# A change to a kernel

A Trainium2 kernel in raw Bass. Each change is traced through the code before it is run; then its result is given, and at the end why.

## The inputs

From the reference program:

~~~python
D_MODEL = 1024
BATCH = 1
SEQ = 256
DEPTH = 1
N_MIXERS = 3
CONF_CONV_WIDTH = 31
POOL_WINDOWS = (2, 4, 8, 16)
POOL_GROUPS = len(POOL_WINDOWS)
POOL_GROUP_DIM = D_MODEL // POOL_GROUPS
SHORT_CONV_WIDTH = 3
FFN_CONV_WIDTH = 3
D_FF = 2816
RMS_EPS = 1e-6
LN_EPS = 1e-5
N_A = (DEPTH + N_MIXERS - 1) // N_MIXERS
N_B = (DEPTH + N_MIXERS - 2) // N_MIXERS
N_C = (DEPTH + N_MIXERS - 3) // N_MIXERS
DEPTH_2 = 2
CHUNK = 64
N_MEM = 256
HEAD_DIM = 64
MIX_WIDTH = (D_MODEL * 3) // 4
N_MIX_HEADS = MIX_WIDTH // HEAD_DIM
MEM_WIDTH = D_MODEL - MIX_WIDTH
N_MEM_HEADS = MEM_WIDTH // HEAD_DIM
DECAY_LORA = 64
AAA_LORA = 64
GATE_LORA = 128
Q_BLOCK = 128
N_MIXERS_2 = 2
N_RWKV = (DEPTH_2 + 1) // 2
N_SB = DEPTH_2 // 2
ALPHA = (2 * DEPTH_2) ** 0.25
BETA = (8 * DEPTH_2) ** -0.25
LNX_EPS = 64e-5
RWKV_SHIFT = 3 * MIX_WIDTH + DECAY_LORA + AAA_LORA + GATE_LORA
RWKV_IN = RWKV_SHIFT + MEM_WIDTH
SB_IN = 3 * MIX_WIDTH + MEM_WIDTH
_drawn_inputs = setup_inputs
def setup_inputs(seed=0):
    out = dict(first_inputs(seed))
    for name, value in second_inputs(seed + 1).items():
        if name != "x":
            out[name + "_2"] = value
    return out
def setup_inputs(seed=0):
    import zlib
    import numpy as np
    out = dict(_drawn_inputs(seed))
    spreads = {}
    factors = {'norm_pre_mix': 3.3,
     'norm_post_mix': 3.123,
     'norm_post_ffn': 3.879,
     'a_pw1_b': 7.69,
     'a_dw_b': 4.049,
     'a_ln_g': 2.985,
     'a_ln_b': 8.0,
     'a_pw2_b': 5.195,
     'f_dw_b': 6.976,
     'rwkv_w_up_2': 8.0,
     'rwkv_k_k_2': 4.919,
     'rwkv_k_a_2': 2.982,
     'rwkv_lnx_g_2': 8.0,
     'rwkv_lnx_b_2': 8.0}
    for name, (base, spread) in spreads.items():
        noise = np.random.default_rng([zlib.crc32(name.encode()), seed]).standard_normal(out[name].shape)
        drawn = base * np.exp(spread * noise) if base else spread * noise
        out[name] = __import__('jax').numpy.asarray(drawn.astype(out[name].dtype))
    for name, factor in factors.items():
        out[name] = (out[name] * factor).astype(out[name].dtype)
    return out
~~~

## The kernel

This version passes the check below. Parts that the changes do not touch are left out, as marked.

~~~python
import math
from contextlib import ExitStack
import concourse.bass as bass
from concourse import mybir
F32 = mybir.dt.float32
F32R = mybir.dt.float32r
ALU = mybir.AluOpType
ACT = mybir.ActivationFunctionType
AX_X = mybir.AxisListType.X
P = 128
SEQ, D, DFF = 256, 1024, 2816
NT = SEQ // P
# ... lines 13 to 18 left out
C = 768
MT6 = C // P
HD = 64
NH, NMH = C // HD, 4
# ... lines 23 to 33 left out
WIDE = DEEP * P
# ... lines 35 to 41 left out
        self.sem, self.total, self.count, self.todo = sem, 0, {}, []
# ... lines 43 to 48 left out
    def up(self, name):
        assert self.todo and self.todo[0] == name, (self.todo[:1], name)
        self.todo.pop(0)
        return self.sem
    def at(self, name):
        return self.count[name]
class Steps:
    def __init__(self, sem):
        self.sem, self.n = sem, 0
# ... lines 58 to 64 left out
class Ring:
# ... lines 66 to 81 left out
    def split_hi(self, act, g):
        act.wait_ge(self.loaded[g % 2], self.load_no[g])
        if g >= 2:
            act.wait_ge(self.used, g - 1)
        w = slice(0, self.width[g])
        act.activation(self.parts[:, g % 2, 0, w], self.raw[:, g % 2, w], ACT.Copy).then_inc(self.hi_done, 1)
# ... lines 88 to 98 left out
def mm3(pe, out, lhs, rhs, start, stop):
    pe.matmul(out, lhs[0], rhs[0], start=start, stop=False)
    pe.matmul(out, lhs[0], rhs[1], start=False, stop=False)
    return pe.matmul(out, lhs[1], rhs[0], start=False, stop=stop)
def param_table():
# ... lines 104 to 113 left out
    table += [(n, C, whole(f"rwkv_{n}_2")) for n in ("w0", "a0", "k_k", "k_a", "r_k", "lnx_g", "lnx_b")]
    first, at = {}, 0
# ... lines 116 to 121 left out
    def up(name, w, cols):
        first[name] = len(ring_a)
        v = w.rearrange("(k p) n -> p k n", p=P)
        for ranges in cols:
            at, dmas = 0, []
            for a, b in ranges:
                dmas.append(((at, at + KD * (b - a)), ("p (k n) -> p k n", {"k": KD}), v[:, :, a:b]))
                at += KD * (b - a)
            ring_a.append(dmas)
# ... lines 131 to 164 left out
def build_program(nc, A, out):
    with ExitStack() as ctx:
# ... lines 167 to 193 left out
        ps = ctx.enter_context(nc.psum_tensor("ps", [P, 8, 512], F32))
# ... lines 195 to 234 left out
        pe_out, pe_in = signal("pe_out"), signal("pe_in")
        act_out, dve_out = signal("act_out"), signal("dve_out")
        pool_out = signal("pool_out")
# ... lines 238 to 422 left out
        def first_block():
# ... lines 424 to 532 left out
            with nc.Block() as block:
# ... lines 534 to 577 left out
                def _(pool):
# ... lines 579 to 594 left out
                    for h in range(2):
                        pool_steps.step(pool, pool.memset(head_ones[h * HD:(h + 1) * HD, h * HD:(h + 1) * HD], 1.0))
                    constants_at.append(pool_steps.n)
                    pool.wait_ge(rest_loaded, 16)
                    for j in range(KD):
# ... lines 600 to 604 left out
                        pool.tensor_tensor(taps[j % 2], mask32.unsqueeze(1).to_broadcast([P, TAPS, QUAD]),
                                           weights.unsqueeze(2).to_broadcast([P, TAPS, QUAD]),
# ... lines 607 to 619 left out
                def _(act):
# ... lines 621 to 624 left out
                    def split_pw2(act, c):
# ... lines 626 to 628 left out
                        for half, done_ in ((slice(0, D), w2_hi), (slice(D, ACH), ring_a.hi_done)):
                            act.activation(ring_a.parts[:, g % 2, 0, half], ring_a.raw[:, g % 2, half],
# ... lines 631 to 642 left out
                    for u in range(4):
                        for i in unit_chunks(u):
                            mod_take(act, i)
                        if u in (0, 3):
                            ring_a.split_hi(act, g_pw1 + u)
# ... lines 648 to 654 left out
                        if u:
                            ring_a.split_hi(act, g_pw1 + u if u < 3 else g_cols)
# ... lines 657 to 673 left out
                    ring_a.split_hi(act, g_cols + 1)
                    SPLIT_AT = {0: [g_cols + 2], 1: [g_cols + 3], 2: [g_cols + 4], 4: [g_cols + 5],
                                6: [g_mem], 7: [g_mem + 1]}
                    for j in range(KD):
                        for i in unit_chunks(UNIT_AT[j]):
                            mod_take(act, i)
                        for g in SPLIT_AT.get(j, ()):
                            ring_a.split_hi(act, g)
# ... lines 682 to 897 left out
                def _(dve):
# ... lines 899 to 901 left out
                    def pw2_lo(c, h):
                        g, half = g_pw2 + c, slice(h * D, (h + 1) * D)
                        dve.wait_ge(ring_a.hi_done if h else w2_hi, g + 1 if h else c + 1)
                        dve.tensor_tensor(ring_a.parts[:, g % 2, 1, half], ring_a.raw[:, g % 2, half],
                                          ring_a.parts[:, g % 2, 0, half].bitcast(F32), ALU.subtract)\
# ... lines 907 to 917 left out
                    def last_low(n):
                        half = slice(n * 2 * WIDE, (n + 1) * 2 * WIDE)
                        dve.wait_ge(ring_a.hi_done, g_pw1 + 4)
                        return dve.tensor_tensor(ring_a.parts[:, 1, 1, half], ring_a.raw[:, 1, half],
                                                 ring_a.parts[:, 1, 0, half].bitcast(F32), ALU.subtract)
# ... lines 923 to 954 left out
                    for j in range(KD):
                        for g in SPLIT_AT.get(j, ()):
# ... lines 957 to 969 left out
                    def normal(q):
# ... lines 971 to 973 left out
                        dve.tensor_tensor(conv[:, pair], conv[:, pair],
                                          rstd.unsqueeze(1).to_broadcast([P, 2, SEQ]), ALU.mult).then_inc(normal_done, 1)
# ... lines 976 to 1057 left out
        def ffn_stage(name, conv, norm, hand, next_a, next_b, take):
# ... lines 1059 to 1087 left out
            def _(sp):
# ... lines 1089 to 1095 left out
                with sp.Fori(1, BODY) as j:
                    for q in range(2):
                        sp.wait_ge(ring_a.lo_done, j * 2 + (sa + q - 1))
                        for half in range(2):
                            sp.dma_start(a_raw[:, q, half * BCH:(half + 1) * BCH].rearrange("p (k n) -> p k n", k=KD),
                                         src[half][:, :, bass.ds(j * 256 + q * P, P)])\
# ... lines 1102 to 1141 left out
            def first_splits(act, dve):
                if act is not None:
                    if conv:
                        act.activation(a_parts[:, 0, 0, BCH:], a_raw[:, 0, BCH:], ACT.Copy).then_inc(ring_a.hi_done, 1)
                    ring_a.split_hi(act, ga + 1)
                    ring_b.split_hi(act, gb)
                    ring_b.split_hi(act, gb + 1)
                else:
# ... lines 1150 to 1157 left out
                    if conv or got_norm is not None:
                        dve.wait_ge(ring_a.hi_done, ga + 2)
                        for half, sem_ in ((slice(0, BCH), half_lo), (slice(BCH, ACH), ring_a.lo_done)):
                            dve.tensor_tensor(a_parts[:, 1, 1, half], a_raw[:, 1, half], a_parts[:, 1, 0, half].bitcast(F32),
# ... lines 1162 to 1167 left out
            def tile_in(act, q, j):
# ... lines 1169 to 1173 left out
                if conv:
                    for buf, src, half in ((cg, gate, 0), (cu, up, NF)):
                        w = col_at("f_dw_w", 2 * 2 * NF + half + q, j)
                        b = col_at("f_dw_b", half + q, j)
# ... lines 1178 to 1192 left out
            def tile_conv(dve, q, j):
# ... lines 1194 to 1196 left out
                for back in (1, 2):
                    for buf, src, half in ((cg, gate, 0), (cu, up, NF)):
                        w = col_at("f_dw_w", (2 - back) * 2 * NF + half + q, j)
                        if back == 2:
                            dve.wait_ge(f_step, j * (2 * per) + (n + (1 if half == 0 else 2)))
# ... lines 1202 to 1315 left out
            def _(act):
# ... lines 1317 to 1329 left out
                if conv:
# ... lines 1331 to 1341 left out
                    ring_a.split_hi(act, next_a)
# ... lines 1343 to 1346 left out
                else:
# ... lines 1348 to 1351 left out
                    if not last:
                        ring_a.split_hi(act, next_a)
# ... lines 1354 to 1388 left out
            def _(dve):
# ... lines 1390 to 1398 left out
                def residual(op, slot, j):
                    w = bass.ds(j * RES_STEP + -RES_STEP, RES_STEP)
                    row = rows_all[:, slot, w].unsqueeze(1).to_broadcast([P, NT, RES_STEP])
# ... lines 1402 to 1500 left out
        def mem_scores_pe(pe, mqT):
            pe.wait_ge(mem_act.sem, mem_act.at("queries"))
            for h in range(NMH):
                r = slice((h % 2) * HD, (h % 2) * HD + HD)
# ... lines 1505 to 1516 left out
        def mem_out_pe(pe, probsT):
            pe.wait_ge(mem_act.sem, mem_act.at("probsT"))
            pe.wait_ge(mem_dve.sem, mem_dve.at("probsT"))
            for h in range(NMH):
                for m in range(2):
                    ins = pe.matmul(ps[(h % 2) * HD:(h % 2) * HD + HD, 6 + h // 2, 0:SEQ],
                                    memv[:, m, h * HD:(h + 1) * HD], probsT[:, 2 * h + m, :],
# ... lines 1524 to 1540 left out
        def mem_probs_dve(dve, probs):
            dve.wait_ge(mem_act.sem, mem_act.at("exp"))
            dve_steps.step(dve, dve.reciprocal(inv, total))
            dve.tensor_tensor(probs, probs, inv.unsqueeze(2).to_broadcast([P, MEM_N, NMEM]),
# ... lines 1545 to 1558 left out
        def rwkv_stages(take):
            z, mqT, lora, g_up, SIG, CUM, Av, KK, BON = carve(
                (20, SEQ), (2, SEQ), (C,), (C,), (MT6, SEQ), (MT6, SEQ), (MT6, SEQ), (MT6, SEQ), (MT6, SEQ))
            R, K, V = (z[:, MT6 * i:MT6 * (i + 1)] for i in range(3))
            low, lowg = z[:, 18], z[:, 19]
            used = (20 + 2) * SEQ + 2 * C + 5 * MT6 * SEQ
            reset_at = []
            reset = gate_m[:, C:D]
            mk = rows_all[:].rearrange("p a n -> p (a n)")[:, 0:16 * P].rearrange("p (m n) -> p m n", n=P)
            level_mask = [mk[:, l] for l in range(6)]
            pair_mask, below, upto = mk[:, 6], mk[:, 7], mk[:, 8]
# ... lines 1570 to 1598 left out
            def _(sp):
                for g in range(g0 + 2, g0 + 12 + 2):
                    ring_a.load(sp, g)
                    if g == g0 + 2:
                        sp.dma_start(lora[0:HD], A["rwkv_w_up_2"][0]).then_inc(lora_loaded, 16)
                        sp.dma_start(lora[HD:P], A["rwkv_a_up_2"][0]).then_inc(lora_loaded, 16)
                        sp.dma_start(g_up, A["rwkv_g_up_2"][0]).then_inc(lora_loaded, 16)
            @block.gpsimd
            def _(pool):
# ... lines 1608 to 1616 left out
                for l in range(6):
                    b = 1 << l
                    view = level_mask[l].rearrange("p (B h w) -> p B h w", h=2, w=b)[:, :, 1]
# ... lines 1620 to 1626 left out
                for m, base in ((below, -1), (upto, 0)):
# ... lines 1628 to 1631 left out
                for h in range(2):
                    r = slice(h * HD, (h + 1) * HD)
                    if h:
                        pool_steps.step(pool, pool.tensor_copy(mk[r, 0:9, 0:HD], mk[r, 0:9, HD:P]))
                    pool_steps.step(pool, pool.tensor_copy(mk[r, 9, 0:HD], ident[r, r]))
            @block.tensor
            def _(pe):
# ... lines 1639 to 1665 left out
                low_rank(slice(0, HD), "decay")
                project(3)
                pe.wait_ge(norm_act.sem, norm_act.at("decay"))
                low_rank(slice(HD, P), "rate")
# ... lines 1670 to 1672 left out
                for t in range(NT):
                    for m in range(MT6):
                        at = t * NH + 2 * m
                        ins = pe.matmul(ps[:, 4, at:at + 2], BON[:, m, t * P:(t + 1) * P], head_ones[:, 0:P:HD],
# ... lines 1677 to 1700 left out
            def _(act):
                def take_out(c):
                    ring_a.wait_used(act, g0 + c)
                    if c == queries:
                        act.activation(mqT, chunk_bank(c), ACT.Copy, scale=HD ** -0.5)\
# ... lines 1706 to 1709 left out
                def next_hi(c):
                    ring_a.split_hi(act, g0 + c)
# ... lines 1712 to 1722 left out
                act.activation(low[0:HD], low[0:HD], ACT.Tanh).then_inc(norm_act.up("low"), 1)
# ... lines 1724 to 1736 left out
                for m in range(MT6):
                    ins = act.activation(BON[:, m], K[:, m], ACT.Square, scale=col("k_k", m))
# ... lines 1739 to 1744 left out
                act.activation(wide.rearrange("p t m (h d) -> p (t m h) d", h=2),
                               norm_inv.unsqueeze(2).to_broadcast([P, NT * NH, HD]), ACT.Copy)\
# ... lines 1747 to 1771 left out
            def _(dve):
# ... lines 1773 to 1813 left out
                for m in range(MT6):
                    ins = dve.scalar_tensor_tensor(key[:, m], K[:, m], col("k_k", m), sum_of[m], ALU.mult, ALU.mult)
# ... lines 1816 to 1818 left out
                dve.tensor_tensor(K, K, BON, ALU.mult).then_inc(norm_dve.up("k"), 1)
# ... lines 1820 to 1837 left out
                for m in range(MT6):
                    ins = dve.scalar_tensor_tensor(BON[:, m], R[:, m], col("r_k", m), K[:, m], ALU.mult, ALU.mult)
                ins.then_inc(norm_dve.up("rk"), 1)
                dve.wait_ge(norm_dve.sem, norm_dve.at("rk"))
                dve.tensor_tensor(K, K, Winv, ALU.mult).then_inc(norm_dve.up("kb"), 1)
                dve.wait_ge(norm_act.sem, norm_act.at("W"))
                dve.tensor_tensor(R, R, CUM, ALU.mult).then_inc(norm_dve.up("rw"), 1)
# ... lines 1845 to 1850 left out
            pairs = [mk[:, i, 0:HD] for i in range(10)]
            return (R, K, V, SIG, Av, BON, CUM, KK, lowg, g_up, w_end, pairs[0:6], *pairs[6:10], used)
        def rwkv_core(R, K, V, Q, BB, BON, CUM, KK, lowg, g_up, w_end, level_mask, pair_mask, below, upto, ident2,
# ... lines 1854 to 1864 left out
            H6 = MT6
            Vt, Qt = (CUM.rearrange("p m t -> p (m t)")[:, i * C:(i + 1) * C] for i in range(2))
            Kt, Bt = (KK.rearrange("p m t -> p (m t)")[:, i * C:(i + 1) * C] for i in range(2))
            tok = (Vt, Qt, Kt, Bt)
# ... lines 1869 to 1872 left out
            free = 20 * SEQ
            LkV, S = piece(free, 2, H6, HD), piece(free + C, H6, HD)
            Z, LT, M0, M1, U, SQ = (piece(used + i * C, 2, H6, HD) for i in range(6))
            M = (M0, M1)
            O = piece(used + 6 * C, MT6, 2, HD)
            assert used + 7 * C <= arena_words and C + H6 * HD <= 2 * SEQ + C
            Dm = gate_m[:, 0:C].rearrange("p (a b c) -> p a b c", a=2, b=H6)
            DT = gate_f[:, 0:C].rearrange("p (a b c) -> p a b c", a=2, b=H6)
            A1 = Z
            Oh = O.rearrange("p m a d -> p (m a) d")
            hs = [small[:, 64 + 12 * i:76 + 12 * i] for i in range(4)]
            half = [slice(0, HD), slice(HD, P)]
            twos, sixes = (ps[:, b:b + 2, :].rearrange("p b n -> p (b n)") for b in (0, 6))
            def turned_pair(i):
                b = 2 if i == 3 else 6
# ... lines 1888 to 1893 stand in the diff
                return slice(T * P + c * CHUNK, T * P + (c + 1) * CHUNK)
            def head(mm, p):
                return slice((2 * mm + p) * HD, (2 * mm + p + 1) * HD)
            def first_chunk(T, c):
                return T == 0 and c == 0
            def last_chunk(T, c):
                return T == NT - 1 and c == 1
# ... lines 1901 to 1911 stand in the diff
                    pe_names += both(("Z", l), T) + (both("LkV", T) if l == 1 else [("tr", T, TURN_AT[l])] if l in TURN_AT else [])
                    act_names += both(("Z", l), T) + (both("LkV", T) if l == 1 else [("tok", T, TURN_AT[l])] if l in TURN_AT else [])
# ... lines 1914 to 1920 stand in the diff
                        dve_names += {1: [("cen", 0)], 2: [("var", 0)], 3: [("inv", 0), ("normal", 0)]}.get(l, [])
                pe_names += [e for n in ("A1", "U0", "Lrk", "Lrb") for e in both(n, T)] + [("G", T)]
                act_names += both("A1", T) + both("U0", T) + [("G", T)] + ([("hi", 0)] if T else [])
                dve_names += [("y", 0), ("yg", 0)] if T else []
                dve_names += [(n, T, p) for p in range(2) for n in ("Lrk", "Lrb")] + ([("lo", 0)] if T else [])
                for c in range(2):
                    if not first_chunk(T, c):
                        pe_names += both(("U", c), T) + both(("RS", c), T)
                        act_names += both(("RS", c), T)
                        dve_names += both(("U", c), T)
                    if not last_chunk(T, c):
                        pe_names += [(("S", c), T)]
                        dve_names += ([] if first_chunk(T, c) else [(("S1", c), T)]) + [(("S", c), T)]
                pe_names += both("O", T)
                dve_names += both("O", T)
            pe_names += [("nt", 1)]
            act_names += [("sq", 1), ("std", 1), ("ln", 1, 0), ("ln", 1, 1), ("hi", 1, 0), ("hi", 1, 1)]
            dve_names += [(n, 1) for n in ("sum", "mean", "cen", "var", "inv", "normal")]
            dve_names += [(n, 1, g) for g in range(2) for n in ("y", "yg")] + [("lo", 1, g) for g in range(2)]
            pe_out.events(pe_names)
            act_out.events(act_names)
            dve_out.events(dve_names)
            pool_out.events(pool_names)
            def split_hi(act, c):
                act.wait_ge(ring_a.loaded[(gw + c) % 2], ring_a.load_no[gw + c])
                if c >= 3:
                    act.wait_ge(ring_a.used, gw + c - 2)
                act.activation(parts_of(c, 0), a_raw[:, (gw + c) % 2], ACT.Copy).then_inc(ring_a.hi_done, 1)
# ... lines 1949 to 1953 left out
            def _(sp):
                for g in range(gw + 2, gw + 5):
                    ring_a.load(sp, g)
                sp.wait_ge(dve_out.sem, dve_out.at(("Lrb", 1, 1)))
                sp.wait_ge(pool_out.sem, pool_out.at((("M", 5), 1, 1)))
# ... lines 1959 to 1961 left out
            @block.tensor
            def _(pe):
                def norm_turn(T):
                    two = sixes
                    pe.wait_ge(dve_out.sem, dve_out.at(("normal", T)))
                    for m in range(MT6):
                        ins = pe.transpose(two[:, m * P:(m + 1) * P], O[:, m], ident[:])
                    ins.then_inc(pe_out.up(("nt", T)), 1)
                def tokens_turned(T, i):
                    two = turned_pair(i)
# ... lines 1972 to 2000 stand in the diff
                    for l in LV:
# ... lines 2002 to 2015 stand in the diff
                            if l < 5:
                                pe.wait_ge(act_out.sem, act_out.at(("LkV", T, 1) if l == 2 else ("tok", T, 1)))
                            tokens_turned(T, TURN_AT[l])
                        if T and l == 4:
                            pe.wait_ge(act_out.sem, act_out.at(("tok", T, 2)))
                            norm_turn(0)
                        for p in range(2):
# ... lines 2023 to 2046 stand in the diff
                                        start=True, stop=True)
# ... lines 2048 to 2055 stand in the diff
                                              Vt[half[c], head(mm, p)], start=mm == 0, stop=False,
                                              skip_group_check=True)
                    for p in range(2):
                        for mm in range(H6):
                            for c in range(2):
                                pe.matmul(bank(3 + 2 * p)[half[c], mm], M0[half[c], p, mm], Vt[half[c], head(mm, p)],
                                          start=mm == 0, stop=False, skip_group_check=True)
                    for c in range(2):
                        if not first_chunk(T, c):
                            pe.wait_ge(act_out.sem, act_out.at(("U0", T, 1)))
                            pe.wait_ge(dve_out.sem, dve_out.at((("S", 0), T) if c else (("S", 1), T - 1)))
                            for mm in range(H6):
                                for p in range(2):
                                    ins = pe.matmul(bank(6 + p)[half[c], mm], A1[half[p], c, mm], S[half[p], mm, :],
                                                    start=True, stop=True)
                                    if mm == H6 - 1:
                                        ins.then_inc(pe_out.up((("U", c), T, p)), 1)
                            pe.wait_ge(act_out.sem, act_out.at((("RS", 0), T, 1) if c and T else ("G", T)))
                            for mm in range(H6):
                                for p in range(2):
                                    ins = pe.matmul(bank(p)[half[c], mm], R[half[p], mm, chunk(T, c)],
                                                    S[half[p], mm, :], start=True, stop=True)
                                    if mm == H6 - 1:
                                        ins.then_inc(pe_out.up((("RS", c), T, p)), 1)
                        if not last_chunk(T, c):
                            if first_chunk(T, c):
                                pe.wait_ge(act_out.sem, act_out.at(("U0", T, 1)))
                            else:
                                pe.wait_ge(dve_out.sem, dve_out.at((("U", c), T, 1)))
                            for mm in range(H6):
                                for p in range(2):
                                    ins = pe.matmul(bank(2 + 2 * c)[half[p], mm], Bt[half[c], head(mm, p)],
                                                    U[half[c], p, mm], start=False, stop=True,
                                                    skip_group_check=True)
                            ins.then_inc(pe_out.up((("S", c), T)), 1)
                    pe.wait_ge(dve_out.sem, dve_out.at((("U", 1), T, 1)))
                    for p in range(2):
                        for mm in range(H6):
                            for c in range(2):
                                ins = pe.matmul(bank(3 + 2 * p)[half[c], mm], M1[half[c], p, mm], U[half[c], p, mm],
# ... lines 2096 to 2114 left out
                down(1, BLOCKS[2:]).then_inc(ring_a.used, 1)
                pe.wait_ge(dve_out.sem, dve_out.at(("lo", 1, 1)))
                down(2, BLOCKS[2:3])
                ring_a.wait_split(pe, gw + 3)
                for one in BLOCKS[:3]:
                    down(3, [one]).then_inc(acc_done, 1)
                down(2, BLOCKS[3:]).then_inc(ring_a.used, 1)
                turn_tokens(pe, hand, 0)
                down(3, BLOCKS[3:]).then_inc(ring_a.used, 1)
                keep_busy(pe, 14)
            @block.scalar
# ... lines 2126 to 2132 stand in the diff
                                   ACT.Square).then_inc(act_out.up(("sq", T)), 1)
                def std(T):
                    act.wait_ge(dve_out.sem, dve_out.at(("var", T)))
                    act.activation(hs[2], hs[1], ACT.Sqrt, bias=eps[:, 2:3], scale=1.0 / HD)\
                        .then_inc(act_out.up(("std", T)), 1)
                def affine_out(T, ms, done=None):
                    act.wait_ge(pe_out.sem, pe_out.at(("nt", T)))
                    for m in ms:
                        ins = act.activation(V[:, m, half_of[T]], sixes[:, m * P:(m + 1) * P], ACT.Identity,
                                             bias=col("lnx_b", m), scale=col("lnx_g", m))
                    if done:
                        ins.then_inc(act_out.up(done), 1)
                mem_hi_act(act)
                for T in range(NT):
                    for p in range(2):
                        act.wait_ge(pe_out.sem, pe_out.at(("LbT", T, p)))
                        if T:
                            act.wait_ge(pool_out.sem, pool_out.at((("M", 5), 0, p)))
                        act.activation(LT[:, p], bank(p), ACT.Copy).then_inc(act_out.up(("LT", T, p)), 1)
                    token_side(T, 0)
                    for l in LV:
                        for p in range(2):
                            act.wait_ge(pe_out.sem, pe_out.at((("Z", l), T, p)))
                            act.activation(Z[:, p], bank(p), ACT.Copy).then_inc(act_out.up((("Z", l), T, p)), 1)
                        if l == 1:
                            for p in range(2):
                                act.wait_ge(pe_out.sem, pe_out.at(("LkV", T, p)))
                                act.activation(LkV[:, p], bank(6 + p), ACT.Copy)\
# ... lines 2161 to 2168 stand in the diff
                            std(0)
                        elif T and l == 4:
                            affine_out(0, range(TRI))
                        elif T and l == 5:
                            affine_out(0, range(TRI, MT6), ("ln", 0))
                    for c in range(2):
                        act.wait_ge(pe_out.sem, pe_out.at(("A1", T, c)))
                        act.activation(A1[:, c], bank(c), ACT.Copy).then_inc(act_out.up(("A1", T, c)), 1)
                    for p in range(2):
                        act.wait_ge(pe_out.sem, pe_out.at(("U0", T, p)))
                        act.activation(U[:, p], bank(6 + p), ACT.Copy).then_inc(act_out.up(("U0", T, p)), 1)
                    act.wait_ge(pe_out.sem, pe_out.at(("G", T)))
                    act.activation(K[:, :, half_of[T]], twos[:, 0:C].rearrange("p (m t) -> p m t", m=MT6), ACT.Copy)\
                        .then_inc(act_out.up(("G", T)), 1)
                    if T:
                        act.wait_ge(dve_out.sem, dve_out.at(("yg", 0)))
# ... lines 2185 to 2191 stand in the diff
                                act.wait_ge(pe_out.sem, pe_out.at((("RS", c), T, p)))
                                if T == 0:
# ... lines 2194 to 2199 stand in the diff
                    affine_out(1, range(TRI * g, TRI * g + TRI), ("ln", 1, g))
                for g in range(2):
                    ms = slice(TRI * g, TRI * g + TRI)
                    act.wait_ge(dve_out.sem, dve_out.at(("yg", 1, g)))
                    act.activation(actT[:, 0, ms, half_of[1]], V[:, ms, half_of[1]], ACT.Copy)\
                        .then_inc(act_out.up(("hi", 1, g)), 1)
                split_hi(act, 3)
                split_hi(act, 4)
                norm_act_side(act, hand, yb, 1.0, norm)
            @block.gpsimd
            def _(pool):
                for T in range(NT):
                    for p in range(2):
# ... lines 2213 to 2221 stand in the diff
                        for p in range(2):
                            if l > 2:
                                pool.wait_ge(pe_out.sem, pe_out.at((("Z", l - 2), T, p)))
                            pool.tensor_tensor(M[l % 2][:, p], LT[:, p], bmask(level_mask[l]),
                                               ALU.mult).then_inc(pool_out.up((("M", l), T, p)), 1)
            @block.vector
            def _(dve):
                wide = lambda s: s.unsqueeze(2).to_broadcast([P, NH, HD])
                def norm_sum(T):
                    dve.wait_ge(dve_out.sem, dve_out.at(("O", T, 1)))
                    dve.tensor_reduce(hs[0], Oh, AX_X, ALU.add).then_inc(dve_out.up(("sum", T)), 1)
                    dve.wait_ge(dve_out.sem, dve_out.at(("sum", T)))
                    dve.tensor_scalar(hs[0], hs[0], 1.0 / HD, None, ALU.mult).then_inc(dve_out.up(("mean", T)), 1)
# ... lines 2235 to 2246 left out
                def gated(ms, T, ln, gate, y, yg):
# ... lines 2248 to 2252 left out
                    dve.tensor_tensor(v, v, K[:, ms, half_of[T]], ALU.mult).then_inc(dve_out.up(yg), 1)
# ... lines 2254 to 2258 left out
                def row_scale(t):
                    dve_steps.step(dve, dve.tensor_tensor(x_tok[:, t], x_tok[:, t], rows[:, 0], ALU.mult))
                def row_shift(t):
                    dve_steps.mark(dve.tensor_tensor(x_tok[:, t], x_tok[:, t], rows[:, 1], ALU.add))
                mem_lo_dve(dve)
                dve.memset(O[0:CHUNK], 0.0).then_inc(dve_out.up("zero"), 1)
                for T in range(NT):
                    for p in range(2):
                        dve.wait_ge(pe_out.sem, pe_out.at(("Lb", T, p)))
                        dve.tensor_tensor(Dm[:, p], bank(2 + p), bmask(pair_mask), ALU.mult)\
                            .then_inc(dve_out.up(("D1", T, p)), 1)
# ... lines 2270 to 2297 stand in the diff
                        elif T and l == 2:
                            norm_var(0)
                        elif T and l == 3:
                            norm_scale(0)
                    if T:
                        gated(slice(0, MT6), 0, ("ln", 0), ("G", 0), ("y", 0), ("yg", 0))
                    for p in range(2):
                        for name, b, dst in (("Lrk", 2, M0), ("Lrb", 4, M1)):
                            dve.wait_ge(pe_out.sem, pe_out.at((name, T, p)))
                            dve.tensor_tensor(dst[:, p], bank(b + p), bmask(upto), ALU.mult)\
                                .then_inc(dve_out.up((name, T, p)), 1)
# ... lines 2309 to 2311 left out
                    for c in range(2):
                        rc = half[c]
                        if not first_chunk(T, c):
                            dve.wait_ge(act_out.sem, act_out.at(("U0", T, 1)))
                            for p in range(2):
                                dve.wait_ge(pe_out.sem, pe_out.at((("U", c), T, p)))
                                dve.tensor_tensor(U[rc, p], U[rc, p], bank(6 + p)[rc], ALU.add)\
                                    .then_inc(dve_out.up((("U", c), T, p)), 1)
                        if not last_chunk(T, c):
                            dve.wait_ge(pe_out.sem, pe_out.at((("S", c), T)))
                            w = w_end[:, :, 2 * T + c:2 * T + c + 1].to_broadcast([P, H6, HD])
                            if first_chunk(T, c):
                                ins = dve.tensor_tensor(S, bank(2), w, ALU.mult)
                            else:
                                dve.tensor_tensor(S, S, bank(2 + 2 * c), ALU.add)\
# ... lines 2327 to 2331 left out
                    for p in range(2):
                        dve.wait_ge(pe_out.sem, pe_out.at(("O", T, p)))
                        dve.tensor_tensor(O[:, :, p], O[:, :, p], bank(3 + 2 * p), ALU.add)\
# ... lines 2335 to 2354 left out
        def stick_stages(take, hand, got_norm):
            W = SEQ + P
            QT, KT, Vt, mqT, sg, kp, later, attT, probs, probsT, mix = carve(
                (MT6, SEQ), (MT6, SEQ), (NT, C), (2, SEQ), (2, 2, W), (2, 2, W), (2, 2, W), (2, 2, W),
# ... lines 2359 to 2367 left out
            bank = lambda c: (c - 1) % 2 if c else 4
# ... lines 2369 to 2380 left out
            pool_out.events([("sg", m) for m in range(MT6)])
# ... lines 2382 to 2391 left out
            def _(pool):
# ... lines 2393 to 2400 left out
                for m in range(MT6):
                    pool.wait_ge(act_out.sem, act_out.at(("sig", m)))
                    diag = sg[:, m % 2, :, P:W]
                    for p in range(2):
                        d = diag[:, p].rearrange("p (a s) -> p a s", a=2)
                        ins = pool.tensor_tensor(d, d, before.unsqueeze(1).to_broadcast([P, 2, P]), ALU.mult)
                    ins.then_inc(pool_out.up(("sg", m)), 1)
            @block.tensor
            def _(pe):
                def project(c, n):
                    g = g0 + c
                    if c == 0 and n == 0:
                        return first_products(pe, got, [ps[:, bank(c), 0:SEQ]], lambda n, k: [
                            ring_a.part(g, s, k * 256, k * 256 + P) for s in range(2)])
                    for k in range(KD):
                        out_ = ps[:, bank(c), n * SEQ:(n + 1) * SEQ]
# ... lines 2417 to 2425 left out
                def scores(m):
# ... lines 2427 to 2429 left out
                    for p in range(2):
                        r = slice(p * HD, p * HD + HD)
# ... lines 2432 to 2445 left out
                def mixed(m):
                    pe.wait_ge(act_out.sem, act_out.at(("attT", m)))
                    pe.wait_ge(act_out.sem, act_out.at(("in", v_at[m // 2])))
                    for p in range(2):
                        r, h = slice(p * HD, p * HD + HD), 2 * m + p
                        v = [Vt[:, t, h * HD:(h + 1) * HD] for t in range(NT)]
# ... lines 2452 to 2527 left out
            def _(act):
                def take_in(c):
                    ring_a.wait_used(act, g0 + c)
                    i = STICK_CHUNKS[c]
                    src = ps[:, bank(c), :].rearrange("p (n t) -> p n t", n=2)
                    dst = (QT[:, 2 * i:2 * i + 2] if i < 3 else KT[:, 2 * i - 6:2 * i - 4] if i < 6
                           else Vt[:, :, (i - 6) * 256:(i - 5) * 256] if i < 9 else mqT)
                    ins = act.activation(dst, src, ACT.Copy, scale=1.0 if 3 <= i < 9 else HD ** -0.5)
# ... lines 2536 to 2556 left out
                def split_hi(c):
                    act.wait_ge(ring_a.loaded[(gw + c) % 2], ring_a.load_no[gw + c])
                    if c > 2:
                        act.wait_ge(ring_a.used, gw + (2 if c == 3 else 1))
                    act.activation(parts_of(c, 0), a_raw[:, (gw + c) % 2], ACT.Copy).then_inc(ring_a.hi_done, 1)
                take[0](act)
                for c in range(1, 11):
                    ring_a.split_hi(act, g0 + c)
# ... lines 2565 to 2594 left out
                ring_a.split_hi(act, gw + 1)
# ... lines 2596 to 2599 left out
                split_hi(2)
# ... lines 2601 to 2603 left out
                split_hi(3)
                split_hi(4)
                norm_act_side(act, hand, yb, 1.0, norm)
            @block.vector
            def _(dve):
                def attention(m):
# ... lines 2610 to 2612 left out
                    for p in range(2):
                        d = buf[:, p, P:W].rearrange("p (a s) -> p a s", a=2)
                        ins = dve.tensor_tensor(d, d, not_before.unsqueeze(1).to_broadcast([P, 2, P]), ALU.max)
# ... lines 2616 to 2627 left out
                    dve.wait_ge(pool_out.sem, pool_out.at(("sg", m)))
# ... lines 2629 to 2718 left out
~~~

## The check

Each version is built for the chip and then run in the instruction-level simulator with its race detector on. The run must end, and the outputs must be finite and agree with the reference within bounds. A version can fail by a data race, a semaphore race, a deadlock, NaN or inf, wrong values, a read of memory that it has not written, or a refusal by the build. The simulator fills memory that was never written with NaN and refuses most reads of bytes that still belong to an earlier tile.

## Change 1, to the kernel above

~~~diff
--- before.py
+++ after.py
@@ -1888,6 +1888,8 @@
                 return ps[:, b:b + 2, :].rearrange("p b n -> p (b n)")
             def bank(b):
                 return ps[:, b, 0:H6 * HD].rearrange("p (m t) -> p m t", m=H6)
+            def margins(p):
+                return ps[:, 3 * p:3 * p + 3, H6 * HD:512].rearrange("p a (b t) -> p a b t", b=2)
             def bmask(m):
                 return m.unsqueeze(1).to_broadcast([P, H6, HD])
             def chunk(T, c):
@@ -1901,11 +1903,11 @@
             pe_names, act_names, dve_names, pool_names = [], [], ["zero"], []
             both = lambda name, T: [(name, T, 0), (name, T, 1)]
             for T in range(NT):
-                pe_names += [e for n in ("LbT", "Lb", "LkT") for e in both(n, T)] + [("tr", T, 0)]
+                pe_names += [e for n in ("LbT", "Lb", "LbTs", "LkT") for e in both(n, T)] + [("tr", T, 0)]
                 act_names += both("LT", T) + [("tok", T, 0)]
-                dve_names += [(n, T, p) for p in range(2) for n in ("D1", ("D", 0))]
-                dve_names += both("LkT", T) + [("DT1", T, 1), (("DT", 0), T, 1)]
-                pool_names += both(("M", 1), T) + [("DT1", T, 0), (("DT", 0), T, 0)]
+                dve_names += [(n, T, p) for p in range(2) for n in ("D1", ("D", 0), "DT1")]
+                dve_names += [(("DT", 0), T, 1)] + both("LkT", T)
+                pool_names += both(("M", 1), T) + [(("DT", 0), T, 0)]
                 if T:
                     dve_names += [("sum", 0), ("mean", 0)]
                 for l in LV:
@@ -1914,7 +1916,7 @@
                     if T and l == 4:
                         pe_names += [("nt", 0)]
                     pe_names += [(n, T, p) for p in range(2) for n in ((("dD", l), ("dDT", l)) if l < 5 else (("dDT", l),))]
-                    dve_names += [(n, T, p) for p in range(2) for n in ((("D", l), ("DT", l)) if l < 5 else (("DT", l),))]
+                    dve_names += (both(("D", l), T) if l < 5 else []) + both(("DT", l), T)
                     pool_names += both(("M", l), T) if l > 1 else []
                     if T:
                         act_names += {2: [("sq", 0)], 3: [("std", 0)], 5: [("ln", 0)]}.get(l, [])
@@ -1972,29 +1974,45 @@
                     for m in range(MT6):
                         ins = pe.transpose(two[:, m * P:(m + 1) * P], (V, Q, K, BB)[i][:, m, half_of[T]], ident[:])
                     ins.then_inc(pe_out.up(("tr", T, i)), 1)
-                def products(T, name, b, lhs, rhs):
+                def products(T, name, out, lhs, rhs, crossed=False):
                     for mm in range(H6):
                         for p in range(2):
                             for c in range(2):
-                                ins = pe.matmul(bank(b + p)[half[c], mm], lhs[half[p], mm, chunk(T, c)],
+                                ins = pe.matmul(out(p, mm)[half[1 - c if crossed else c]], lhs[half[p], mm, chunk(T, c)],
                                                 rhs[half[p], mm, chunk(T, c)], start=True, stop=True)
                             if mm == H6 - 1:
                                 ins.then_inc(pe_out.up((name, T, p)), 1)
-                def squares(p, b, lhs, rhs):
+                def in_banks(b):
+                    return lambda p, mm: bank(b + p)[:, mm]
+                def in_margins(p, mm):
+                    return margins(p)[:, mm // 2, mm % 2]
+                def across(p, b, lhs, rhs, away):
                     for mm in range(H6):
                         for c in range(2):
-                            ins = pe.matmul(bank(b)[half[c], mm], lhs[half[c], p, mm], rhs[half[c], p, mm],
+                            frm = half[1 - c if away else c]
+                            ins = pe.matmul(bank(b)[half[c if away else 1 - c], mm], lhs[frm, p, mm], rhs[frm, p, mm],
                                             start=True, stop=True)
                     return ins
+                def increments(p, T, l):
+                    for mm in range(H6):
+                        for c in range(2):
+                            at = half[1 - c]
+                            d = pe.matmul(bank(2 + p)[half[c], mm], DT[at, p, mm], Z[at, p, mm],
+                                          start=True, stop=True) if l < 5 else None
+                            dt = pe.matmul(bank(4 + p)[at, mm], Z[at, p, mm], DT[at, p, mm], start=True, stop=True)
+                    if l < 5:
+                        d.then_inc(pe_out.up((("dD", l), T, p)), 1)
+                    dt.then_inc(pe_out.up((("dDT", l), T, p)), 1)
                 for T in range(NT):
                     if T:
                         pe.wait_ge(act_out.sem, act_out.at((("RS", 1), 0, 1)))
-                    products(T, "LbT", 0, BB, Q)
+                    products(T, "LbT", in_banks(0), BB, Q)
                     if T:
                         pe.wait_ge(dve_out.sem, dve_out.at((("S", 1), 0)))
                         pe.wait_ge(dve_out.sem, dve_out.at(("O", 0, 1)))
-                    products(T, "Lb", 2, Q, BB)
-                    products(T, "LkT", 4, K, Q)
+                    products(T, "Lb", in_banks(2), Q, BB)
+                    products(T, "LbTs", in_banks(4), BB, Q, crossed=True)
+                    products(T, "LkT", in_margins, K, Q)
                     if T == 0:
                         pe.wait_ge(mem_dve.sem, mem_dve.at("lo"))
                     tokens_turned(T, 0)
@@ -2002,14 +2020,14 @@
                         for p in range(2):
                             pe.wait_ge(pool_out.sem, pool_out.at((("M", l), T, p)))
                             pe.wait_ge(dve_out.sem, dve_out.at((("D", l - 1), T, p)))
-                            squares(p, p, M[l % 2], Dm).then_inc(pe_out.up((("Z", l), T, p)), 1)
+                            across(p, p, M[l % 2], Dm, False).then_inc(pe_out.up((("Z", l), T, p)), 1)
                         if l == 1:
                             pe.wait_ge(act_out.sem, act_out.at(("tok", T, 0)))
                             for p in range(2):
                                 pe.wait_ge(dve_out.sem, dve_out.at(("LkT", T, p)))
                                 for mm in range(H6):
                                     for c in range(2):
-                                        ins = pe.matmul(bank(6 + p)[half[c], mm], U[half[c], p, mm],
+                                        ins = pe.matmul(bank(6 + p)[half[1 - c], mm], U[half[c], p, mm],
                                                         Vt[half[c], head(mm, p)], start=True, stop=True)
                                 ins.then_inc(pe_out.up(("LkV", T, p)), 1)
                         elif l in TURN_AT:
@@ -2023,24 +2041,24 @@
                             pe.wait_ge(act_out.sem, act_out.at((("Z", l), T, p)))
                             made = dve_out if l > 1 or p else pool_out
                             pe.wait_ge(made.sem, made.at((("DT", l - 1), T, p)))
-                            if l < 5:
-                                squares(p, 2 + p, DT, Z).then_inc(pe_out.up((("dD", l), T, p)), 1)
-                            squares(p, 4 + p, Z, DT).then_inc(pe_out.up((("dDT", l), T, p)), 1)
+                            increments(p, T, l)
                     for p in range(2):
                         pe.wait_ge(dve_out.sem, dve_out.at((("DT", 5), T, p)))
-                    for c in range(2):
-                        for mm in range(H6):
+                    for mm in range(H6):
+                        for c in range(2):
+                            at = half[1 - c]
                             for p in range(2):
-                                ins = pe.matmul(bank(c)[half[p], mm], Qt[half[c], head(mm, p)], DT[half[c], p, mm],
+                                ins = pe.matmul(bank(c)[half[p], mm], Qt[at, head(mm, p)], DT[at, p, mm],
                                                 start=True, stop=True)
-                        ins.then_inc(pe_out.up(("A1", T, c)), 1)
+                            if mm == H6 - 1:
+                                ins.then_inc(pe_out.up(("A1", T, c)), 1)
                     pe.wait_ge(act_out.sem, act_out.at(("tok", T, 3)))
                     if T:
                         pe.wait_ge(act_out.sem, act_out.at(("ln", 0)))
                     for p in range(2):
-                        squares(p, 6 + p, DT, LkV).then_inc(pe_out.up(("U0", T, p)), 1)
-                    products(T, "Lrk", 2, K, R)
-                    products(T, "Lrb", 4, BB, R)
+                        across(p, 6 + p, DT, LkV, True).then_inc(pe_out.up(("U0", T, p)), 1)
+                    products(T, "Lrk", in_banks(2), K, R)
+                    products(T, "Lrb", in_banks(4), BB, R)
                     pe.wait_ge(act_out.sem, act_out.at(("A1", T, 1)))
                     for m in range(MT6):
                         ins = pe.matmul(twos[:, m * P:(m + 1) * P], g_up[:, m * P:(m + 1) * P], lowg[:, half_of[T]],
@@ -2048,8 +2066,8 @@
                     ins.then_inc(pe_out.up(("G", T)), 1)
                     for p in range(2):
                         pe.wait_ge(dve_out.sem, dve_out.at(("Lrb", T, p)))
-                    for c in range(2):
-                        for mm in range(H6):
+                    for mm in range(H6):
+                        for c in range(2):
                             for p in range(2):
                                 if not last_chunk(T, c):
                                     pe.matmul(bank(2 + 2 * c)[half[p], mm], Kt[half[c], head(mm, p)],
@@ -2126,7 +2144,12 @@
             def _(act):
                 def token_side(T, i):
                     act.wait_ge(pe_out.sem, pe_out.at(("tr", T, i)))
-                    act.activation(tok[i], turned_pair(i)[:, 0:C], ACT.Copy).then_inc(act_out.up(("tok", T, i)), 1)
+                    if i == 1:
+                        act.activation(Qt[half[1]], turned_pair(i)[half[0], 0:C], ACT.Copy)
+                        ins = act.activation(Qt[half[0]], turned_pair(i)[half[1], 0:C], ACT.Copy)
+                    else:
+                        ins = act.activation(tok[i], turned_pair(i)[:, 0:C], ACT.Copy)
+                    ins.then_inc(act_out.up(("tok", T, i)), 1)
                 def square(T):
                     act.wait_ge(dve_out.sem, dve_out.at(("cen", T)))
                     act.activation(SQ.rearrange("p a b c -> p (a b c)"), O.rearrange("p m a d -> p (m a d)"),
@@ -2161,8 +2184,8 @@
                                     .then_inc(act_out.up(("LkV", T, p)), 1)
                         elif l in TURN_AT:
                             token_side(T, TURN_AT[l])
-                        if T == 0 and l in (1, 4):
-                            split_hi(act, l // 4)
+                        if T == 0 and l == 4:
+                            split_hi(act, 0)
                         if T and l == 2:
                             square(0)
                         elif T and l == 3:
@@ -2185,7 +2208,7 @@
                         act.activation(actT[:, 0, 0:MT6, half_of[0]], V[:, :, half_of[0]], ACT.Copy)\
                             .then_inc(act_out.up(("hi", 0)), 1)
                     else:
-                        split_hi(act, 2)
+                        split_hi(act, 1)
                     for c in range(2):
                         if not first_chunk(T, c):
                             for p in range(2):
@@ -2194,6 +2217,8 @@
                                     act.wait_ge(dve_out.sem, dve_out.at("zero"))
                                 act.activation(O[half[c], :, p], bank(p)[half[c]], ACT.Copy)\
                                     .then_inc(act_out.up((("RS", c), T, p)), 1)
+                    if T == 0:
+                        split_hi(act, 2)
                 square(1)
                 std(1)
                 for g in range(2):
@@ -2213,9 +2238,7 @@
                         pool.wait_ge(act_out.sem, act_out.at(("LT", T, p)))
                         pool.tensor_tensor(M[1][:, p], LT[:, p], bmask(level_mask[1]),
                                            ALU.mult).then_inc(pool_out.up((("M", 1), T, p)), 1)
-                    pool.tensor_tensor(DT[:, 0], LT[:, 0], bmask(level_mask[0]), ALU.mult)\
-                        .then_inc(pool_out.up(("DT1", T, 0)), 1)
-                    pool.wait_ge(pool_out.sem, pool_out.at(("DT1", T, 0)))
+                    pool.wait_ge(dve_out.sem, dve_out.at(("DT1", T, 0)))
                     pool.tensor_tensor(DT[:, 0], DT[:, 0], bmask(ident2), ALU.add)\
                         .then_inc(pool_out.up((("DT", 0), T, 0)), 1)
                     for l in LV[1:]:
@@ -2270,28 +2293,30 @@
                         dve.wait_ge(dve_out.sem, dve_out.at(("D1", T, p)))
                         dve.tensor_tensor(Dm[:, p], Dm[:, p], bmask(ident2), ALU.add)\
                             .then_inc(dve_out.up((("D", 0), T, p)), 1)
-                    for p in range(2):
-                        dve.wait_ge(pe_out.sem, pe_out.at(("LkT", T, p)))
-                        dve.tensor_tensor(U[:, p], bank(4 + p), bmask(below), ALU.mult)\
-                            .then_inc(dve_out.up(("LkT", T, p)), 1)
-                    dve.wait_ge(act_out.sem, act_out.at(("LT", T, 1)))
-                    dve.tensor_tensor(DT[:, 1], LT[:, 1], bmask(level_mask[0]), ALU.mult)\
-                        .then_inc(dve_out.up(("DT1", T, 1)), 1)
+                        dve.wait_ge(pe_out.sem, pe_out.at(("LbTs", T, p)))
+                        dve.tensor_tensor(DT[:, p], bank(4 + p), bmask(level_mask[0]), ALU.mult)\
+                            .then_inc(dve_out.up(("DT1", T, p)), 1)
                     dve.wait_ge(dve_out.sem, dve_out.at(("DT1", T, 1)))
                     dve.tensor_tensor(DT[:, 1], DT[:, 1], bmask(ident2), ALU.add)\
                         .then_inc(dve_out.up((("DT", 0), T, 1)), 1)
+                    for p in range(2):
+                        dve.wait_ge(pe_out.sem, pe_out.at(("LkT", T, p)))
+                        dve.tensor_tensor(U[:, p].rearrange("p (a b) t -> p a b t", b=2), margins(p),
+                                          below.unsqueeze(1).unsqueeze(1).to_broadcast([P, 3, 2, HD]), ALU.mult)\
+                            .then_inc(dve_out.up(("LkT", T, p)), 1)
                     if T:
                         norm_sum(0)
                     for l in LV:
-                        for p in range(2):
-                            if l < 5:
+                        if l < 5:
+                            for p in range(2):
                                 dve.wait_ge(pe_out.sem, pe_out.at((("dD", l), T, p)))
                                 dve.tensor_tensor(Dm[:, p], Dm[:, p], bank(2 + p), ALU.add)\
                                     .then_inc(dve_out.up((("D", l), T, p)), 1)
+                        for p in range(2):
                             dve.wait_ge(pe_out.sem, pe_out.at((("dDT", l), T, p)))
                             dve.tensor_tensor(DT[:, p], DT[:, p], bank(4 + p), ALU.add)\
                                 .then_inc(dve_out.up((("DT", l), T, p)), 1)
-                        if T == 0 and l == 2:
+                        if T == 0 and l == 5:
                             split_lo(dve, 0)
                         elif T and l == 1:
                             norm_centre(0)
~~~

### Trace

1. Hunks in order, without judgement.
   - 1888: new view `margins(p)`, columns 384:512 of banks 3p..3p+2.
   - 1901/1914: event lists. `LbTs` is added on PE, `DT1` of p=0 moves to DVE, and D/DT are regrouped.
   - 1972: `products` takes an output function. `squares` becomes `across`, `increments` is added, `LbTs` goes to banks 4,5 and `LkT` to the margins.
   - 2002/2023: Z and LkV land in the opposite half. A1, U0 and the Kt loop are reordered or swapped.
   - 2126: `Qt` is written with its halves exchanged.
   - 2161/2185/2194: ACT splits 0, 1 and 2 move later.
   - 2213/2270: Pool waits on DVE's DT1. DVE forms DT from banks 4,5 and U from the margins, and its D/DT order changes.

2. Is the half swap consistent? For chunk c, `LbTs` with `crossed=True` writes half[1-c], so DT sits in half[1-c]. `across(p, p, M[l % 2], Dm, False)` reads half[c] and writes half[1-c], so Z sits with DT. In `increments`, c=0 has `at`=half[1]: d contracts DT[at] with Z[at] into half[0], where Dm lives, and dt goes to `at`, where DT lives. LkV is written to half[1-c] from U and Vt in half[c]. U0 with `away` reads half[1-c] and writes half[c]. A1 contracts `Qt[at]` with `DT[at]`, and ACT puts Q's tokens in exchanged halves. The two halves of `mk` carry one pattern, from the copy `mk[r, 0:9, HD:P]` for h=1. The values agree.

3. Shapes: `margins(p)` is [128,3,2,64], and `in_margins` at mm=0, 3, 5 picks (0,0), (1,1), (2,1). `U[:, p]` regrouped is [128,3,2,64], matching the broadcast of `below`. That is three free dims, and only one tensor input comes from PSUM. Contraction in one half with output in the other already appears in the U and RS matmuls. Legal.

4. Event order. PE: `LbT`, `Lb`, `LbTs`, `LkT`, each p0 then p1, then `tr`. In `increments`, dD is taken before dDT. A1's increments at mm=5 come c0 then c1. DVE: D1, D0, DT1 per p, then DT0 of p=1, then LkT p0, p1. In the levels, both D and then both DT. Pool: M1 twice, then DT0 of p=0. All match the lists.

5. Can the new DVE order lock? For l=1, D of p=1 waits dD of p=1. PE issues that after `increments(0)`, which needs Z and DT0 of p=0. Pool's DT0 needs only DVE's DT1 of p=0. Nothing there waits on DT of level 1, and l=4 has the same form one level up. At l=5 there is no dD and `d` is never used. No cycle.

6. Byte reuse. dDT at l=1 overwrites bank 4+p, which DVE read for DT1; PE waits for DT0, which follows DT1. Z at l=1 overwrites bank p after M1, which needs LT. T=1 writes banks 4,5 after the waits for `(("S", 1), 0)` and `("O", 0, 1)`. G covers bank 0's margin through `twos`, but LkV needed LkT's read long before. For T=1 the wait on RS of T=0 follows ACT's read of G. Bytes are ordered.

7. The split moves. ACT does split 0 at l=4, and DVE's `split_lo(dve, 0)` is at l=5, after it. Split 2 now follows ACT's RS for T=0. The lines that place DVE's other two `split_lo` calls are left out, so no cycle can be shown there.

8. Qt's two ACT copies carry one increment, on the second. The Trainium skill's PSUM page gives ScalarE a strict FIFO queue, and the existing `affine_out` likewise increments only on its last instruction. The first copy's completion therefore rests on that order. Closed with that ground.

9. Do the margins share banks with work in flight? Take T=0. PE signals LbT, and ACT runs `act.activation(LT[:, p], bank(p), ...)`, a read of banks 0 and 1. PE runs on through Lb and LbTs to `products(T, "LkT", in_margins, K, Q)`. For p=0, mm=0,1 writes bank 0, mm=2,3 bank 1 and mm=4,5 bank 2. No wait stands between Lb and LkT in either trip, so nothing orders this write with ACT's read of banks 0,1. The same holds for DVE's D1 read of `bank(2 + p)` (bank 2 against p=0, bank 3 against p=1) and its DT1 read of `bank(4 + p)` against p=1's mm=2..5.

10. The opposite direction. DVE reads `margins(0)` in banks 0,1,2 and `margins(1)` in banks 3,4,5 as its LkT step. PE's Z at l=1 waits only for M1 and D0, and both can be met before that DVE step. So `across(p, p, ...)` writes banks 0,1 while DVE may read the same banks. The wait for DVE's `("LkT", T, p)` comes after Z.

11. Does disjoint address make this safe? The skill's PSUM page says no: two engines in one bank and quadrant at once collide even at disjoint columns, and guards must go by bank and quadrant. Here all 128 partitions are touched on both sides, so quadrants do not separate them. In the earlier form LkT had banks 4,5 to itself until DVE's read, so this exposure is new. The untouched code even orders RS of c=1 behind ACT's read of RS c=0, though they use different halves of one bank.

12. Are the overlaps likely in time? D1 reads 384 fp32 elements from PSUM on DVE, per p. Lb's signal precedes LkT by only the 24 small LbTs matmuls, and D1, D0 and DT1 for two p follow it on DVE. DVE may still be reading banks 2 to 5 when LkT starts. The bytes never overlap, so a purely byte-level detector would stay silent.

13. Other PE pairs. In `increments`, rows half[1] write bank 2+p's half[0] and rows half[0] write its half[1]; in bank 4+p each goes to its own half. Different quadrants, so no row-tile clash. A1 uses one row half per bank. `start=mm == 0` in the Kt loop still opens each bank and half once, because c selects the bank.

14. Values, counts and byte-level ordering hold. The first fault met is the unordered LkT write to banks 0 to 5 against ACT's and DVE's reads, followed by DVE's margin read against Z. The forecast is a PSUM bank conflict reported as a data race. The reservation is a detector that compares only bytes, under which the version would pass.

Verdict before the run: it fails with a data race (chance of passing: 42 in 100).

### Result

The version failed with a data race.

~~~text
PsumBankConflict: PSUM bank conflict (core 0): PE WRITE(ps) and the earlier Activation READ(ps) both use PSUM bank 0, partitions 0-31, and nothing orders them: the earlier instruction is Activation instruction #427 and engine PE is only synchronized with Activation instructions through #425.
Prior Instruction I-6953 : ACT Activation wait:S[pe_out]>=1 out=[dt.float32@arena_set+15616:[[20306, 128], [1, 384]]] in=[dt.float32@ps_set:[[4096, 128], [1, 384]], 0, 1, 0] func=ActivationFunctionType.Copy  update:S[act_out]++1
Current Instruction I-5351 :  PE Matmult out=[dt.float32@ps_set+384:[[4096, 64], [1, 64]]] in=[dt.float32@arena_set+7168:[[20306, 64], [1, 64]], dt.float32@arena_set+1536:[[20306, 64], [1, 64]]] start_tensor_calc=True stop_tensor_calc=True tile_size=(64, 64) tile_position=(0, 0) 
~~~

## Trying a fix

Steps 9 to 11 found this fault: the write at `ps_set+384` is `LkT` in bank 0's margin, and Activation #427 is the `LT` read, unordered with PE, which knows Activation only through #425. Step 9's DVE reads and step 10's `Z` write need the same cure, by bank.

~~~diff
--- before.py
+++ after.py
@@ -2013,4 +2013,6 @@
                     products(T, "Lb", in_banks(2), Q, BB)
                     products(T, "LbTs", in_banks(4), BB, Q, crossed=True)
+                    pe.wait_ge(act_out.sem, act_out.at(("LT", T, 1)))
+                    pe.wait_ge(dve_out.sem, dve_out.at(("DT1", T, 1)))
                     products(T, "LkT", in_margins, K, Q)
                     if T == 0:
@@ -2020,5 +2022,5 @@
                         for p in range(2):
                             pe.wait_ge(pool_out.sem, pool_out.at((("M", l), T, p)))
-                            pe.wait_ge(dve_out.sem, dve_out.at((("D", l - 1), T, p)))
+                            pe.wait_ge(dve_out.sem, dve_out.at(("LkT", T, 0) if l == 1 else (("D", l - 1), T, p)))
                             across(p, p, M[l % 2], Dm, False).then_inc(pe_out.up((("Z", l), T, p)), 1)
                         if l == 1:
~~~

The waits for `LT` and `DT1` of p=1 put every read of banks 0 to 5 before `LkT`. Waiting for DVE's `LkT` of p=0, which its list places after both D0 events, covers D0 and frees banks 0 to 2 before `Z`; the existing wait for p=1 precedes `increments`. The events awaited need only PE work already issued, so no cycle appears. The moved splits, whose DVE partners are partly left out, remain the chief risk. Chance of passing: 82 in 100.

The patched version passed the check.

The run confirms the pair of waits and the wait before `Z` together; no run tested either hunk alone, and the patched version was not run on a chip. The patch cures the fault by ordering the bank accesses. It gives up `LkT`'s overlap with ACT's and DVE's reads, and at l=1 `Z`'s with DVE's `margins(0)` read. Moving `LkT`, with its waits and its events in `pe_names`, behind `tokens_turned(T, 0)` is another place, untested.

## Why change 1 failed

The rule is order by bank and partitions, which the Trainium skill's PSUM page also gives. Before the change, `LkT` used banks 4 and 5, which ACT's `LT` read and DVE's D1 read do not touch.

A chip is exposed too: that page measured PE writes against ScalarE reads in one bank and quadrant raising `PSUM_COLLISION` even at disjoint columns. Whether these two would overlap in time was not run.

The trace in hindsight. The forecast was right, for the right cause. Steps 9 and 11 decided it, and the result settles step 14's doubt: the detector compares banks. No printed run reported step 10's second fault.

Step 13 left out three PE pairs. `LbT` of p=1 and `LkT` of p=0 (mm=2,3) write bank 1 from different row halves into the same partitions, and so do `LbTs` of p=0 and `LkT` of p=1 (mm=2,3) in bank 4. The patched version's waits for `LT` and `DT1` order both. The third is `LkT` of p=0 (mm=0 to 3) and `Z` at l=1 with c=1, in banks 0 and 1; the wait for `("LkT", T, 0)` orders it.

Step 12: "by only the 24 small LbTs matmuls" holds for Lb's p=1 signal; p=0's comes 26 matmuls ahead, since two p=1 matmuls of Lb follow it.

Step 8 closes completion on a FIFO queue; that part is unchanged in the patched version. Step 5's "needs only DVE's DT1 of p=0" is too narrow: Pool's DT0 also follows Pool's two M1 instructions, which wait for ACT's `LT` of both p. Neither waits on DT of level 1, so the conclusion stands. Step 7 rested on left-out lines.

To carry over. When a change parks a result in unused columns of PSUM banks already in use, list every other engine's access to the same quadrants of those banks, and every TensorE write there from another row tile, and find a wait ordering it, because disjoint columns do not separate two engines, or two row tiles, in one bank and quadrant.
